# A change to a kernel

A Trainium2 kernel in raw Bass. Each change is traced through the code before it is run; then its result is given, and at the end why.

## The inputs

From the reference program:

~~~python
D_MODEL = 1024
BATCH = 1
SEQ = 256
DEPTH = 2
DEC_BATCH = 8
DEC_SEQ = 8
PAST_LEN = 1024
PAGE_SIZE = 128
N_EVEN = (DEPTH + 1) // 2
N_ODD = DEPTH // 2
D_A = D_MODEL // 2
DH_A = 64
H_A = D_A // DH_A
R_DECAY = 64
R_ICLR = 64
R_GATE = 128
A_PROJ = 3 * D_A + R_DECAY + R_ICLR + R_GATE
GN_EPS = 64e-5
D_B = D_MODEL // 2
H_B = 4
C_B = D_B // H_B
CHUNK = 128
D_C = D_MODEL // 2
H_C = 8
DH_C = D_C // H_C
CONV_W = 4
LRU_C = 8.0
D_D = D_MODEL // 2
H_D = 8
DH_D = D_D // H_D
DILATED = ((128, 1), (512, 4), (2048, 16))
WINDOW_MAX = 2048
ATT_BLOCK = 128
N_BUCKETS = 32
BUCKET_MAX_DIST = WINDOW_MAX
NEG_BIG = -1e30
N_GROUPS = 4
EXP_PER_GROUP = 4
N_EXPERTS = N_GROUPS * EXP_PER_GROUP
TOP_K_INNER = 2
D_EXPERT = 512
NORM_EPS = 1e-6
kernel_name = 'hybrid_rwkv7_gmlp_rglru_dilated_hmoe_step'
~~~

The reference program's inputs, by name, type and shape:

~~~text
x_prompt: float32 [1, 256, 1024]
x_sample: float32 [8, 8, 1024]
state_wkv: float32 [1, 8, 8, 64, 64]
state_shift: float32 [1, 8, 1792]
state_conv: float32 [1, 8, 3, 512]
state_rglru: float32 [1, 8, 512]
cache_k: float32 [1, 8, 1024, 8, 64]
cache_v: float32 [1, 8, 1024, 8, 64]
norm_mix: float32 [2, 1024]
norm_ffn: float32 [2, 1024]
norm_final: float32 [1024]
w_in_even: float32 [1, 1024, 2816]
w_out_even: float32 [1, 1024, 1024]
shift_mu: float32 [1, 1792]
decay_w0: float32 [1, 512]
decay_up: float32 [1, 64, 512]
iclr_a0: float32 [1, 512]
iclr_up: float32 [1, 64, 512]
gate_up: float32 [1, 128, 512]
key_k: float32 [1, 512]
key_a: float32 [1, 512]
bonus_r_k: float32 [1, 8, 64]
lnx_g: float32 [1, 512]
lnx_b: float32 [1, 512]
sgu_norm_g: float32 [1, 512]
sgu_norm_b: float32 [1, 512]
sgu_w: float32 [1, 4, 128, 128]
sgu_b: float32 [1, 4, 128]
w_in_odd: float32 [1, 1024, 2560]
w_out_odd: float32 [1, 1024, 1024]
conv_w: float32 [1, 4, 512]
conv_b: float32 [1, 512]
rgate_w: float32 [1, 8, 64, 64]
rgate_b: float32 [1, 512]
igate_w: float32 [1, 8, 64, 64]
igate_b: float32 [1, 512]
lru_lambda: float32 [1, 512]
rel_bias: float32 [32, 8]
router_group_w: float32 [2, 1024, 4]
router_group_b: float32 [2, 4]
router_expert_w: float32 [2, 1024, 16]
router_expert_b: float32 [2, 16]
exp_w_gate: float32 [2, 16, 1024, 512]
exp_w_up: float32 [2, 16, 1024, 512]
exp_w_down: float32 [2, 16, 512, 1024]
~~~

## The kernel

This version passes the check below. Parts that the changes do not touch are left out, as marked.

~~~python
from contextlib import ExitStack
import concourse.bass as bass
from concourse import mybir
F32 = mybir.dt.float32
F32R = mybir.dt.float32r
ALU = mybir.AluOpType
ACT = mybir.ActivationFunctionType
AX = mybir.AxisListType.X
P = 128
D = 1024
KT = D // P
TP = 256
NB, NS = 8, 8
TS = NB * NS
T = TP + TS
HT = 4
A_TILES = 14
NE = 16
# ... lines 19 to 24 left out
OLD_KEYS = FAR + NEAR
NEG = -1e30
IN0_CHUNKS, OUT_CHUNKS, IN1_CHUNKS, EXPERT_CHUNKS = 11, 4, 10, 6
MOE_CHUNKS = NE * EXPERT_CHUNKS
# ... lines 29 to 74 left out
def decoder_layers(nc, ins, outs, stop=None):
    with ExitStack() as ctx:
# ... lines 77 to 79 left out
        def S(name):
            if name not in made:
                made[name] = ctx.enter_context(nc.semaphore(name))
            return made[name]
        xt = sb("xt", [P, KT, T])
        h32 = sb("h32", [P, KT, T])
        h_hi = sb("h_hi", [P, KT, T], F32R)
        h_lo = sb("h_lo", [P, KT, T], F32R)
        raw = sb("raw", [P, RAW_RING, CHUNK_ELEMS])
        w_hi = sb("w_hi", [P, W_RING, CHUNK_ELEMS], F32R)
        w_lo = sb("w_lo", [P, W_RING, CHUNK_ELEMS], F32R)
        hid = sb("hid", [P, HT, T])
        hid_hi = sb("hid_hi", [P, HT, T], F32R)
        hid_lo = sb("hid_lo", [P, HT, T], F32R)
        consts = sb("consts", [P, NCONST])
        params = sb("params", [P, NPARAM])
        router = sb("router_sb", [P, 2, KT, 20])
        small = sb("small", [P, 380])
        ARENA = 22144
        ARENA_AT = 229344 - 4 * ARENA
        def overlay(name, at, shape, dt):
            return nc.alloc_sbuf_tensor_at(name, shape, dt, offset=ARENA_AT + 4 * at)
        arena = overlay("arena", 0, [P, ARENA], F32)
# ... lines 103 to 108 stand in the diff
            return consts[0:rows, at:at + n]
        def par(name, i):
            return params[:, PCOL[name][0] + i:PCOL[name][0] + i + 1]
        def par_over(name, n, inner):
            at = PCOL[name][0]
            return params[:, at:at + n].unsqueeze(2).broadcast_to((P, n, inner))
        def take(at, *shape, part=P):
            n = 1
            for s in shape:
                n *= s
            assert at + n <= ARENA, (at, n)
            v = arena[0:part, at:at + n]
            if len(shape) == 2:
                return v.rearrange("p (a b) -> p a b", a=shape[0])
            if len(shape) == 3:
                return v.rearrange("p (a b c) -> p a b c", a=shape[0], b=shape[1])
            if len(shape) == 4:
                return v.rearrange("p (a b c d) -> p a b c d", a=shape[0], b=shape[1], c=shape[2])
            return v
        ident, ones, head_ones = const("ident"), const("ones"), const("head_ones")
        lt = small[:, 0:60].rearrange("p (a b) -> p a b", a=3)
# ... lines 130 to 136 left out
        s_root, s_rstd = take(NE * T, T), take(NE * T + T, T)
        logits_ch = s_root[0:20, :]
        gates_ch = s_rstd[0:16, :]
        gate_all = take(0, NE * T)
# ... lines 141 to 179 left out
        def load_chunk(eng, c):
            if RAW_LAST[c] is not None:
                eng.wait_ge(S("w_lo_made"), RAW_LAST[c] + 1)
            eng.dma_start(raw_chunk(c), ins["stream"][c]).then_inc(S(f"raw_loaded{RAW_SLOT[c]}"), 16)
        def split_hi(eng, c):
# ... lines 185 to 189 left out
            eng.activation(hi_slot(W_SLOT[c]), raw_chunk(c), ACT.Copy).then_inc(S("w_hi_made"), 1)
        def split_lo(eng, c):
            if c >= STREAM:
                return
            eng.wait_ge(S("w_hi_made"), c + 1)
            eng.tensor_tensor(lo_slot(W_SLOT[c]), raw_chunk(c), hi_slot(W_SLOT[c]), ALU.subtract).then_inc(S("w_lo_made"), 1)
# ... lines 196 to 204 left out
        def norm_act(eng, i, split, ready=None, between=None):
# ... lines 206 to 212 left out
            eng.activation(s_root, ps[:, 0, 0:T], ACT.Sqrt, bias=eps_norm, scale=1.0 / D).then_inc(S("norm_root"), 1)
            if split:
                norm_split_hi(eng, i)
        def norm_split_hi(eng, i):
            for q in range(2):
                eng.wait_ge(S("norm_h"), KT * i + 4 * (q + 1))
                eng.activation(h_hi[:, 4 * q:4 * q + 4, :], h32[:, 4 * q:4 * q + 4, :], ACT.Copy).then_inc(S("norm_hi"), 1)
# ... lines 220 to 233 left out
        def norm_split_lo(eng, i):
            for q in range(2):
                eng.wait_ge(S("norm_hi"), 2 * i + q + 1)
                eng.tensor_tensor(h_lo[:, 4 * q:4 * q + 4, :], h32[:, 4 * q:4 * q + 4, :],
                                  h_hi[:, 4 * q:4 * q + 4, :], ALU.subtract).then_inc(S("norm_lo"), 1)
        def half_product(eng, bank, slot, m, x_hi, x_lo, k0, start, stop):
            hi, lo = (v(slot).rearrange("p (k n) -> p k n", k=4) for v in (hi_slot, lo_slot))
            cols = slice(P * m, P * m + P)
            for k in range(4):
                eng.matmul(ps[:, bank, 0:T], hi[:, k, cols], x_hi[:, k0 + k, :], start=(start and k == 0), stop=False)
                eng.matmul(ps[:, bank, 0:T], hi[:, k, cols], x_lo[:, k0 + k, :], start=False, stop=False)
                mm = eng.matmul(ps[:, bank, 0:T], lo[:, k, cols], x_hi[:, k0 + k, :], start=False, stop=(stop and k == 3))
            return mm
        def dense_products(eng, at):
# ... lines 248 to 258 left out
            def up(c, e, it=None):
                more = 0 if it is None else 2 * HT * it
                for half in range(2):
                    chunk_ready(c + half, it)
                    for m in range(HT):
                        if e % NE and half == 0:
# ... lines 265 to 267 left out
            def down(c, e, it=None):
                eng.wait_ge(S("hid_lo_made"), e + 1 + (0 if it is None else it))
                for half in range(2):
                    chunk_ready(c + half, it)
                    for m in range(HT):
                        if half and (e + 1) % NE:
                            eng.wait_ge(S("down_added"), 2 * HT * e + m + 1 + (0 if it is None else 2 * HT * it))
                        elif half:
                            eng.wait_ge(S("final_added"), KT * (e // NE) + m + 1)
                        mm = half_product(eng, 4 + m, (c - at + half) % 2, m, hid_hi, hid_lo, 0, True, True)
                        mm.then_inc(S("tile_done"), 1)
            return gate, up, down
        def moe_pe(eng, layer, at):
            ni, e0 = 1 + 2 * layer, NE * layer
# ... lines 282 to 316 left out
        def dense_pe(eng, layer, at):
            ni, e0 = 1 + 2 * layer, NE * layer
# ... lines 319 to 331 left out
            for e in range(NE):
# ... lines 333 to 336 left out
            eng.wait_ge(S("gate_rows"), 16 * layer + NE)
            with eng.Fori(0, NE - 1) as it:
# ... lines 339 to 341 left out
            down(at + MOE_CHUNKS - 2, e0 + NE - 1)
            for name, n in (("turned_route", 4), ("gathered", 8), ("hid_turned", NE), ("moved", 32)):
                eng.sem_inc(S(name), n)
        def moe_act(eng, layer, at, taken):
            ni, e0 = 1 + 2 * layer, NE * layer
# ... lines 347 to 356 left out
            def keep_tokens(n):
# ... lines 358 to 360 left out
                eng.activation(h_tok[0:b - a, i, 512 * half:512 * half + 512], ps[0:b - a, n % 4, :], ACT.Copy).then_inc(S("h_kept"), 1)
# ... lines 362 to 374 left out
        def dense_split_hi(eng, at, c, it=None):
# ... lines 376 to 378 left out
            eng.activation(hi_slot((c - at) % 2), raw_chunk(c), ACT.Copy).then_inc(S("w_hi_made"), 1)
        def dense_split_lo(eng, at, c, it=None):
            eng.wait_ge(S("w_hi_made"), c + 1 + (0 if it is None else EXPERT_CHUNKS * it))
            n = (c - at) % 2
            eng.tensor_tensor(lo_slot(n), raw_chunk(c), hi_slot(n), ALU.subtract).then_inc(S("w_lo_made"), 1)
        def dense_act(eng, layer, at):
            ni, e0 = 1 + 2 * layer, NE * layer
            norm_split_hi(eng, ni)
            def silu(e, it=None):
                if e:
                    eng.wait_ge(S("hid_lo_made"), e + (0 if it is None else it))
                for m in range(HT):
                    eng.wait_ge(S("tile_done"), tile(at + 1 if it is None else at + 5, m) + (0 if it is None else EXPERT_TILES * it))
                    eng.activation(hid[:, m, :], ps[:, m, 0:T], ACT.Silu).then_inc(S("silu_made"), 1)
                    if m % 2:
                        dense_split_hi(eng, at, (at + (2 if e == e0 else 6)) + m // 2, it)
            def hidden(e, it=None):
                eng.wait_ge(S("hid_made"), e + 1 + (0 if it is None else it))
                eng.activation(hid_hi[:, :, :], hid[:, :, :], ACT.Copy).then_inc(S("hid_hi_made"), 1)
            silu(e0)
            dense_split_hi(eng, at, at + 4)
            dense_split_hi(eng, at, at + 5)
            eng.wait_ge(S("gates_back"), layer + 1)
            eng.activation(gates_ch, ps[0:16, 0, 0:T], ACT.Copy).then_inc(S("gates_ch"), 1)
            for e in range(NE):
                eng.wait_ge(S("gate_bc"), 16 * layer + e + 1)
                eng.activation(gate_all[:, T * e:T * e + T], ps[:, 1 + e % 3, 0:T], ACT.Copy).then_inc(S("gate_rows"), 1)
            hidden(e0)
            with eng.Fori(0, NE - 1) as it:
                silu(e0 + 1, it)
# ... lines 409 to 415 stand in the diff
            split_lo(eng, at)
            split_lo(eng, at + 1)
            norm_dve(eng, ni, f"norm_ffn{layer}", False)
            def over(v, m):
                return v.broadcast_to((P, 3, m))
            eng.wait_ge(S("logits_tok"), layer + 1)
            eng.tensor_copy(lt[:, 0:2, :], ps[:, 5, 0:40].rearrange("p (a b) -> p a b", a=2)).then_inc(S("routed"), 1)
            eng.tensor_copy(lt[0:64, 2, :], ps[0:64, 5, 40:60]).then_inc(S("routed"), 1)
            eng.wait_ge(S("routed"), 2 * layer + 2)
            r = [rs[:, i, :].unsqueeze(2) for i in range(12)]
            first4 = const("first")[:, 0:4].unsqueeze(1).broadcast_to((P, 3, 4))
            first16 = const("first")[:, 4:20].unsqueeze(1).broadcast_to((P, 3, 16))
            lg, le = lt[:, :, 0:4], lt[:, :, 4:20]
            next_reads(eng, eng.tensor_reduce(r[0], lg, AX, ALU.max))
            next_reads(eng, eng.tensor_tensor(ra[:, :, 0:4], lg, over(r[0], 4), ALU.is_equal))
            next_reads(eng, eng.tensor_tensor(ra[:, :, 0:4], ra[:, :, 0:4], first4, ALU.mult))
            next_reads(eng, eng.tensor_reduce(r[1], ra[:, :, 0:4], AX, ALU.max))
            next_reads(eng, eng.tensor_tensor(ra[:, :, 0:4], ra[:, :, 0:4], over(r[1], 4), ALU.is_equal))
            eng.tensor_tensor(rb[:, :, 0:4], lg, over(r[0], 4), ALU.subtract).then_inc(S("group_shifted"), 1)
            for i in range(4):
                last = eng.tensor_copy(rc[:, :, 4 * i:4 * i + 4], ra[:, :, i:i + 1].broadcast_to((P, 3, 4)))
            next_reads(eng, last)
            next_reads(eng, eng.tensor_tensor(le, le, rc[:, :, 0:16], ALU.mult))
            next_reads(eng, eng.tensor_scalar(rc[:, :, 0:16], rc[:, :, 0:16], 1.0, -NEG, ALU.subtract, ALU.mult))
# ... lines 440 to 451 left out
            eng.tensor_tensor(r[6], r[3], r[2], ALU.subtract).then_inc(S("pair_shifted"), 1)
# ... lines 453 to 473 left out
        def dense_dve(eng, layer, at):
            ni, e0 = 1 + 2 * layer, NE * layer
# ... lines 476 to 482 left out
            def hidden(e, it=None):
# ... lines 484 to 486 left out
                eng.tensor_tensor(hid[:, :, :], hid[:, :, :], ps[:, 4:8, 0:T], ALU.mult).then_inc(S("hid_made"), 1)
                eng.wait_ge(S("hid_hi_made"), e + 1 + more)
                eng.tensor_tensor(hid_lo[:, :, :], hid[:, :, :], hid_hi[:, :, :], ALU.subtract).then_inc(S("hid_lo_made"), 1)
# ... lines 490 to 492 left out
                    more = 0 if it is None else 2 * HT * it
                    eng.wait_ge(S("tile_done"), tile(at + MOE_CHUNKS - 2 if it is None else at + 6, m) + (0 if it is None else EXPERT_TILES * it))
                    if e > e0 or it is not None:
                        v = 2 * HT * (e - 1) + m + 1
                        if v > 0:
                            eng.wait_ge(S("down_added"), v + more)
                    eng.tensor_tensor(xt[:, m, :], xt[:, m, :], ps[:, 4 + m % HT, 0:T], ALU.add).then_inc(S(done), 1)
                    if m % HT == HT - 1 and c is not None:
                        dense_split_lo(eng, at, c + m // HT, it)
            for c in range(2, 6):
                dense_split_lo(eng, at, at + c)
            eng.wait_ge(S("gate_rows"), 16 * layer + NE)
            gated(e0)
            hidden(e0)
            with eng.Fori(0, NE - 1) as it:
                dense_split_lo(eng, at, at + 6, it)
                dense_split_lo(eng, at, at + 7, it)
                gated(e0 + 1, it)
                add_down(e0, it, at + 8)
                dense_split_lo(eng, at, at + 10, it)
                dense_split_lo(eng, at, at + 11, it)
# ... lines 514 to 520 stand in the diff
            return eng.value_load(flag[0:1, 0:1], min_val=0, max_val=1)
        TOKEN_TILES = ((0, 128), (128, 256), (256, 320))
        flag = small[:, 378:379].bitcast(mybir.dt.int32)
        h_tok = take(0, 3, D)
# ... lines 525 to 533 stand in the diff
        GATE_BANK, UP_BANK, TURN_BANK, DOWN_BANK, MOVE_BANK = 0, 1, 2, 3, 5
        GATHER_BANKS = (7, 5)
        SCATTERED = ((), (0, 1, 2), (3, 4, 5), (6, 7))
        def expert_chunk(at, e):
            return at + (EXPERT_CHUNKS * e - 2 if e else 0)
        def sorted_pe(eng, layer, at):
            e0 = NE * layer
            def product(c, q, bank, between=None):
                xh, xl = x_hi[:, q % 2], x_lo[:, q % 2]
                for n in range(2):
                    eng.wait_ge(S("x_lo_made"), 2 * (4 * layer + q) + n + 1)
                    eng.wait_ge(S("w_lo_made"), c + n + 1)
                    hi, lo = (v(W_SLOT[c + n]).rearrange("p (k n) -> p k n", k=4) for v in (hi_slot, lo_slot))
                    out = ps[:, bank, :]
                    for k in range(4):
                        eng.matmul(out, xh[:, 4 * n + k, :], hi[:, k, :], start=(n == 0 and k == 0), stop=False)
                        eng.matmul(out, xh[:, 4 * n + k, :], lo[:, k, :], start=False, stop=False)
                        mm = eng.matmul(out, xl[:, 4 * n + k, :], hi[:, k, :], start=False, stop=(n == 1 and k == 3))
                    mm.then_inc(S("tile_done"), 4)
                    if n == 0 and between is not None:
                        between()
            def turn(e):
                eng.wait_ge(S("hid_made"), e0 + e + 1)
                if e0 + e:
                    eng.wait_ge(S("hid_lo_made"), e0 + e)
                for f in range(HT):
                    mm = eng.transpose(ps[:, TURN_BANK, P * f:P * f + P], h_tok_hid[:, P * f:P * f + P], ident)
                mm.then_inc(S("hid_turned"), 1)
            def down(c, e):
                eng.wait_ge(S("hid_lo_made"), e0 + e + 1)
                for n in range(2):
                    if e % 4 == 0 and 4 * layer + e // 4:
                        eng.wait_ge(S("y_kept"), 2 * (4 * layer + e // 4 - 1) + n + 1)
                    eng.wait_ge(S("w_lo_made"), c + n + 1)
                    hi, lo = (v(W_SLOT[c + n]).rearrange("p (k n) -> p k n", k=4) for v in (hi_slot, lo_slot))
                    out = ps[:, DOWN_BANK + n, :]
                    for k in range(HT):
                        eng.matmul(out, ht_hi[:, k, :], hi[:, k, :], start=(e % 4 == 0 and k == 0), stop=False)
                        eng.matmul(out, ht_hi[:, k, :], lo[:, k, :], start=False, stop=False)
                        mm = eng.matmul(out, ht_lo[:, k, :], hi[:, k, :], start=False, stop=(e % 4 == 3 and k == HT - 1))
                    mm.then_inc(S("tile_done"), 4)
            def gather(q):
                for half in range(2):
                    if q >= 2:
                        eng.wait_ge(S("down_added"), 2 * HT * e0 + 32 * (q - 2) + 4 * (6, 7)[half])
                    for k in range(4):
                        for i, (a, b) in enumerate(TOKEN_TILES):
                            mm = eng.matmul(ps[:, GATHER_BANKS[half], P * k:P * k + P], h_tok[0:b - a, i, 512 * half + P * k:512 * half + P * k + P],
                                            select[0:b - a, q, i, :], start=(i == 0), stop=(i == 2))
                    mm.then_inc(S("gathered"), 1)
            def scatter(q, ks):
                for k in ks:
                    eng.wait_ge(S("y_kept"), 2 * (4 * layer + q) + k // 4 + 1)
                    if k >= 3 and q == 3:
# ... lines 588 to 595 stand in the diff
                for i, (a, b) in enumerate(TOKEN_TILES):
                    mm = eng.matmul(ps[:, 1 + g, T:PG], select[0:b - a, g, i, :], gates_tok[0:b - a, i, :], start=(i == 0), stop=(i == 2))
                mm.then_inc(S("turned_route"), 1)
            eng.wait_ge(S("h_kept"), 6 * layer + 6)
            eng.wait_ge(S("select_made"), 4 * layer + 1)
            gather(0)
            for g in range(4):
                eng.wait_ge(S("select_made"), 4 * layer + g + 1)
                place_rows(g)
            for e in range(NE):
                q, i = e // 4, e % 4
                c = expert_chunk(at, e)
                if e0 + e:
                    eng.wait_ge(S("silu_made"), HT * (e0 + e))
                product(c, q, GATE_BANK, (lambda: turn(e - 1)) if e else None)
                if e:
                    down(c + 2, e - 1)
                if i == 3 and q < 3:
                    gather(q + 1)
                if e0 + e:
                    eng.wait_ge(S("hid_made"), e0 + e)
                if e == 0:
                    eng.wait_ge(S("route_kept"), 4 * layer + 4)
                product(c + (4 if e else 2), q, UP_BANK)
                if q and i < 3:
                    scatter(q - 1, SCATTERED[i + 1])
            turn(NE - 1)
            down(at + MOE_CHUNKS - 2, NE - 1)
            eng.wait_ge(S("down_added"), 2 * HT * e0 + 96)
            scatter(3, range(KT))
            for name, n in (("gates_back", 1), ("gate_bc", NE)):
                eng.sem_inc(S(name), n)
        def sorted_act(eng, layer, at):
            e0 = NE * layer
            def hid_split(e):
                eng.wait_ge(S("hid_turned"), e0 + e + 1)
                eng.activation(ht_hi, ps[:, TURN_BANK, :].rearrange("p (k n) -> p k n", k=HT), ACT.Copy).then_inc(S("hid_hi_made"), 1)
            def y_keep(q, half):
                c = expert_chunk(at, 4 * q + 4) + 2 if q < 3 else at + MOE_CHUNKS - 2
# ... lines 635 to 641 stand in the diff
                   .then_inc(S("x_hi_made"), 1)
            x_split(0, 0)
# ... lines 644 to 650 stand in the diff
                q, i = e // 4, e % 4
                c = expert_chunk(at, e)
                if e:
                    hid_split(e - 1)
                last = at + MOE_CHUNKS
                todo = [n for n in range(c + 4, c + (10 if e else 8)) if n < last]
                for n in todo[0:1]:
                    split_hi(eng, n)
                eng.wait_ge(S("tile_done"), tiles_through(c + 1))
                eng.activation(h_tok_hid, ps[:, GATE_BANK, :], ACT.Silu).then_inc(S("silu_made"), HT)
                for n in todo[1:3]:
                    split_hi(eng, n)
                if q and i == 0:
                    y_keep(q - 1, 0)
                    y_keep(q - 1, 1)
                for n in todo[3:4]:
                    split_hi(eng, n)
                if q < 3 and i == 3:
                    x_split(q + 1, 0)
                    x_split(q + 1, 1)
                for n in todo[4:]:
                    split_hi(eng, n)
            hid_split(NE - 1)
            y_keep(3, 0)
            y_keep(3, 1)
            for name, n in (("norm_hi", 2), ("gates_ch", 1), ("gate_rows", NE)):
                eng.sem_inc(S(name), n)
        def sorted_dve(eng, layer, at):
            e0 = NE * layer
            def hid_split(e):
                eng.wait_ge(S("hid_hi_made"), e0 + e + 1)
                eng.tensor_tensor(ht_lo, ps[:, TURN_BANK, :].rearrange("p (k n) -> p k n", k=HT), ht_hi, ALU.subtract).then_inc(S("hid_lo_made"), 1)
            def add(q, ks):
                for k in ks:
                    eng.wait_ge(S("moved"), 32 * layer + 8 * q + k + 1)
                    mm = eng.tensor_tensor(xt[:, k, :], xt[:, k, :], ps[:, MOVE_BANK + k % 3, 0:T], ALU.add)
                    if q < 3:
                        mm.then_inc(S("down_added"), 4)
                    else:
                        mm.then_inc(S("final_added"), 1)
            def x_split(q, half):
                eng.wait_ge(S("x_hi_made"), 2 * (4 * layer + q) + half + 1)
# ... lines 693 to 698 stand in the diff
                last.then_inc(S("select_made"), 1)
            x_split(0, 0)
            x_split(0, 1)
            split_lo(eng, at + 2)
            split_lo(eng, at + 3)
            for e in range(NE):
                q, i = e // 4, e % 4
                c = expert_chunk(at, e)
                if e:
                    hid_split(e - 1)
                if q:
# ... lines 710 to 729 stand in the diff
            eng.sem_inc(S("gated"), NE)
        def project_pe(eng, n, at, chunks, free=None):
            for i in range(2 * chunks):
                c = at + i // 2
                if i % 2 == 0:
                    eng.wait_ge(S("w_lo_made"), c + 1)
                if i >= 8:
                    eng.wait_ge(S(f"{n}_taken"), i - 7)
                mm = tile_product(eng, i % 8, W_SLOT[c], i % 2, h_hi, h_lo)
                mm.then_inc(S("tile_done"), 1)
        def out_proj_act(eng, at):
            for c in range(OUT_CHUNKS):
                split_hi(eng, at + c)
        def out_proj_dve(eng, n, at):
            split_lo(eng, at)
            split_lo(eng, at + 1)
            for i in range(KT):
                eng.wait_ge(S("tile_done"), tile(at, i))
                eng.tensor_tensor(xt[:, i, :], xt[:, i, :], ps[:, i, 0:T], ALU.add).then_inc(S(f"{n}_taken"), 1)
                if i in (1, 3):
                    split_lo(eng, at + 2 + i // 2)
# ... lines 751 to 758 left out
        def mix0_act(eng):
# ... lines 760 to 765 left out
            for i in range(2 * IN0_CHUNKS):
                eng.wait_ge(S("tile_done"), tile(AT_IN0, i))
                if i < A_TILES:
# ... lines 769 to 775 left out
                    eng.activation(a, pa, ACT.Copy)
                    eng.activation(b, pb, ACT.Copy).then_inc(S("in0_taken"), 1)
                    v = p_ring[:, i % 4, 257:329].rearrange("p (b s) -> p b s", b=NB)
                    eng.activation(v[:, :, 0:1], shift0[:, i, :].unsqueeze(2), ACT.Copy).then_inc(S("ring_filled"), 1)
# ... lines 780 to 796 left out
            for i in range(3):
                eng.wait_ge(S("vn_turned"), i + 1)
                n = P if i < 2 else TS
                eng.activation(vn_tok[0:n, i, :], ps[0:n, 2 + i, :], ACT.Copy).then_inc(S("vn_tok_made"), 1)
            eng.wait_ge(S("gmlp_made"), HT)
            eng.activation(h_hi[:, 4:8, :], gu, ACT.Copy).then_inc(S("y_hi"), 1)
# ... lines 803 to 818 left out
            eng.activation(h_hi[:, 0:4, :], s1, ACT.Copy).then_inc(S("y_hi"), 1)
        def mix0_dve(eng):
# ... lines 821 to 826 left out
            split_lo(eng, AT_IN0)
            split_lo(eng, AT_IN0 + 1)
            for i in range(A_TILES):
# ... lines 830 to 833 left out
                now, before, to = ring_parts(i, 0), ring_parts(i, 1), prompt_sample(xs[:, i, :])
                eng.tensor_tensor(d[0], before[0], now[0], ALU.subtract)
                eng.tensor_tensor(d[1], before[1], now[1], ALU.subtract).then_inc(S("shift_diff"), 1)
                eng.wait_ge(S("shift_diff"), i + 1)
                eng.scalar_tensor_tensor(to[0], d[0], par("shift_mu", i), now[0], ALU.mult, ALU.add)
                eng.scalar_tensor_tensor(to[1], d[1], par("shift_mu", i), now[1], ALU.mult, ALU.add).then_inc(S("shift_mixed"), 1)
                if i % 2 and i // 2 + 2 < IN0_CHUNKS:
                    split_lo(eng, AT_IN0 + i // 2 + 2)
            for c in range(A_TILES // 2 + 2, IN0_CHUNKS):
                split_lo(eng, AT_IN0 + c)
# ... lines 844 to 851 left out
            eng.tensor_tensor(s1, s2, s1, ALU.subtract).then_inc(S("mix0_vector"), 1)
# ... lines 853 to 855 left out
            next_reads(eng, eng.tensor_tensor(gv, gv, g_rstd.unsqueeze(1).broadcast_to((P, HT, T)), ALU.subtract))
# ... lines 857 to 859 left out
            for j in range(HT):
                last = eng.scalar_tensor_tensor(gv[:, j, :], gv[:, j, :], par("sgu_g", j), g_rstd, ALU.mult, ALU.mult)
# ... lines 862 to 871 left out
            eng.wait_ge(S("y_hi"), 1)
            eng.tensor_tensor(h_lo[:, 4:8, :], gu, h_hi[:, 4:8, :], ALU.subtract).then_inc(S("y_lo"), 1)
# ... lines 874 to 881 left out
            for j in range(HT):
                last = eng.tensor_scalar(s3[:, j, :], s4[:, j, :], 1.0, par("key_a", j), ALU.subtract, ALU.mult)
# ... lines 884 to 914 left out
            eng.wait_ge(S("y_hi"), 2)
            eng.tensor_tensor(h_lo[:, 0:4, :], s1, h_hi[:, 0:4, :], ALU.subtract).then_inc(S("y_lo"), 1)
        sq_gv = take(G0 + 6144, HT, T)
        def mix0_pe(eng):
# ... lines 919 to 956 left out
            eng.wait_ge(S("y_lo"), 1)
# ... lines 958 to 968 left out
            eng.wait_ge(S("y_lo"), 2)
# ... lines 970 to 973 left out
        def half(bank, par, n=64):
            return ps[:, bank + par, 0:HT * n].rearrange("p (j t) -> p j t", j=HT)
        def wkv_group_pe(eng, g):
            rows = P if g < 2 else 64
# ... lines 978 to 997 left out
            a, b = C * parts(g)[0][0], C * parts(g)[0][0] + rows
            for bank, v in ((6, V_T), (7, s4)):
                for j in range(HT):
                    mm = eng.transpose(ps[0:rows, bank, P * j:P * j + P], v[:, j, a:b], ident)
# ... lines 1002 to 1008 left out
            for j in range(HT):
                mm = eng.transpose(ps[0:rows, 2, P * j:P * j + P], K_T[:, j, a:b], ident)
# ... lines 1011 to 1081 left out
        def wkv_group_act(eng, g):
            rows = P if g < 2 else 64
            for i, (bank, to) in enumerate(((6, v_tok), (7, b_tok), (2, k_tok))):
                eng.wait_ge(S("turned"), 3 * g + i + 1)
                eng.activation(to[0:rows, :, :].rearrange("p h v -> p (h v)"), ps[0:rows, bank, :], ACT.Copy).then_inc(S("tok_kept"), 1)
        def wkv_group_dve(eng, g):
            rows = P if g < 2 else 64
            n = 3 if g < 2 else 0
            base = SOLVES[g]
            mask = const("mask_prompt" if g < 2 else "mask_sample", rows)
            over = lambda m, k: m.unsqueeze(1).broadcast_to((rows, HT, k))
# ... lines 1093 to 1097 left out
            sl = lambda v: v[0:rows, :, :]
            q4 = lambda v, par: v[0:rows, HT * par:HT * par + HT, :]
            eng.wait_ge(S("gram"), 3 * g + 1)
            for par in range(2):
                eng.tensor_tensor(q4(gb_m, par), half(0, par, 128)[0:rows], over(mask, 128), ALU.mult).then_inc(S("gram_kept"), 1)
            eng.wait_ge(S("gram_kept"), 4 * g + 2)
            d8 = const("diag8", rows).unsqueeze(1).broadcast_to((rows, 8, 64))
            eye = const("eye64", rows).unsqueeze(1).broadcast_to((rows, 8, 64))
            next_reads(eng, eng.tensor_tensor(sl(dd), gb_m[0:rows, :, 0:64], d8, ALU.mult))
            eng.wait_ge(S("gram"), 3 * g + 2)
            for par in range(2):
                eng.tensor_tensor(q4(ee, par), half(4, par)[0:rows], over(const("low8", rows), 64), ALU.mult)
                for low, name in ((lo16, "low16"), (lo32, "low32"), (lo64, "low64"))[:n]:
                    eng.tensor_tensor(q4(low, par), half(4, par)[0:rows], over(const(name, rows), 64), ALU.mult)
            eng.tensor_tensor(sl(pp), sl(dd), eye, ALU.add).then_inc(S("diag_made"), 1)
            eng.wait_ge(S("gram"), 3 * g + 3)
            for par in range(2):
                eng.tensor_tensor(q4(gk_m, par), half(2, par, 128)[0:rows], over(mask, 128), ALU.mult).then_inc(S("gram_kept"), 1)
            eng.wait_ge(S("gram_kept"), 4 * g + 4)
            next_reads(eng, eng.tensor_tensor(sl(qq), sl(ee), eye, ALU.add))
            def take2(to, bank, add=None):
                for par in range(2):
                    if add is None:
                        last = eng.tensor_copy(q4(to, par), half(bank, par)[0:rows])
                    else:
                        last = eng.tensor_tensor(q4(to, par), q4(to, par), half(bank, par)[0:rows], ALU.add)
# ... lines 1124 to 1150 left out
            for c, o in parts(g):
                r = slice(o, o + 64)
# ... lines 1153 to 1163 left out
                for par in range(2):
                    src = half(0, par)[r] if g < 2 else ps[r, 2, :].rearrange("p (j w t) -> p j w t", j=HT, w=2)[:, :, par, :]
                    last = eng.tensor_tensor(ee[r, HT * par:HT * par + HT, :], dd[r, HT * par:HT * par + HT, :], src, ALU.add)
# ... lines 1167 to 1223 left out
        bias_p, bias_s = take(13952, 8, 384), take(17024, OLD_KEYS + 4 * TS)
        lru_w = take(18304, 2, HT, P)
        conv0, lru0 = take(19328, HT, NB, 3), take(19424, HT, NB)
        count_p, count_s = take(19456, 384), take(19840, OLD_KEYS + 4 * TS)
# ... lines 1228 to 1248 left out
        def load_kv(eng, n):
# ... lines 1250 to 1253 left out
            eng.dma_start(kv[:, n % KV_RING, 0:n_floats], ins[f"{what}_{('far', 'near')[half]}"][b]).then_inc(S(f"kv_loaded{n % KV_RING}"), 16)
# ... lines 1255 to 1262 left out
        def mix1_act(eng):
# ... lines 1264 to 1273 left out
            for i in range(2 * IN1_CHUNKS):
# ... lines 1275 to 1278 left out
                elif i < 8:
                    a, b = xe_parts(j, 0)
                    pa, pb = prompt_sample(src)
                    eng.activation(a, pa, ACT.Copy)
                    eng.activation(b, pb, ACT.Copy).then_inc(S("in1_taken"), 1)
                elif i < 12:
                    eng.activation(q1[:, j, :], src, ACT.Copy, scale=0.125).then_inc(S("in1_taken"), 1)
                else:
                    eng.activation((k1 if i < 16 else v1)[:, j, :], src, ACT.Copy).then_inc(S("in1_taken"), 1)
# ... lines 1288 to 1301 left out
            eng.activation(h_hi[:, 0:4, :], gy, ACT.Copy).then_inc(S("y_hi"), 1)
            eng.wait_ge(S("y_lo"), 3)
            for i in range(3):
                n = P if i < 2 else TS
                eng.wait_ge(S("v1_turned"), i + 1)
                eng.activation(v1_tok[0:n, i, :], ps[0:n, 5 + i, :], ACT.Copy).then_inc(S("v1_tok_made"), 1)
# ... lines 1308 to 1313 left out
            def prompt_turned(h):
                eng.wait_ge(S("p_turned"), h + 1)
                eng.activation(pt_p[h % 2], ps[:, 2 + h % 2, 0:384], ACT.Copy).then_inc(S("p_tok_made"), 1)
# ... lines 1317 to 1326 left out
            def sample_turned(p):
                r = p % 2
                for n, (a, b, rows) in enumerate(((0, 2, P), (2, 6, P), (6, 7, 64))):
                    eng.wait_ge(S("s_turned"), 3 * p + n + 1)
                    eng.activation(pt_s[0:rows, r, a:b, :].rearrange("p a b -> p (a b)"), ps[0:rows, 6 + n % 2, 0:P * (b - a)], ACT.Copy)\
# ... lines 1332 to 1338 left out
            eng.activation(h_hi[:, 4:8, :], q1, ACT.Copy).then_inc(S("y_hi"), 1)
        def mix1_dve(eng):
# ... lines 1341 to 1345 left out
            split_lo(eng, AT_IN1)
            split_lo(eng, AT_IN1 + 1)
# ... lines 1348 to 1358 left out
            next_reads(eng, eng.tensor_scalar(lam[:, 4, :], lam[:, 2, :], 1.0, None, ALU.subtract))
            next_reads(eng, eng.tensor_tensor(lam[:, 4, :], lam[:, 1, :], lam[:, 4, :], ALU.subtract))
# ... lines 1361 to 1367 left out
            split_lo(eng, AT_IN1 + 2)
            split_lo(eng, AT_IN1 + 3)
            split_lo(eng, AT_IN1 + 4)
            for j in range(HT):
                eng.wait_ge(S("in1_taken"), 4 + j + 1)
                eng.wait_ge(S("mix1_vector"), MIX1_VECTOR["xe_lead"])
                to = prompt_sample(xc[:, j, :])
                for tap in range(4):
                    src = xe_parts(j, 3 - tap)
                    for n in range(2):
                        if tap == 0:
                            last = eng.tensor_scalar(to[n], src[n], par("conv_w", j), par("conv_b", j), ALU.mult, ALU.add)
                        else:
                            last = eng.scalar_tensor_tensor(to[n], src[n], par("conv_w", HT * tap + j), to[n], ALU.mult, ALU.add)
                    next_reads(eng, last)
                if j % 2:
                    split_lo(eng, AT_IN1 + 5 + j // 2)
# ... lines 1385 to 1389 left out
            for c in range(7, IN1_CHUNKS):
                split_lo(eng, AT_IN1 + c)
# ... lines 1392 to 1414 left out
            eng.wait_ge(S("y_hi"), 3)
            eng.tensor_tensor(h_lo[:, 0:4, :], gy, h_hi[:, 0:4, :], ALU.subtract).then_inc(S("y_lo"), 1)
            eng.wait_ge(S("y_lo"), 3)
# ... lines 1418 to 1421 left out
            def prompt_max(h):
# ... lines 1423 to 1426 left out
                next_reads(eng, eng.tensor_tensor(score_p[:, r, :], ps[:, r, 0:384], bias_p[:, h, :], ALU.add))
# ... lines 1428 to 1445 left out
            def sample_queries(p):
# ... lines 1447 to 1449 left out
                for bb in range(2):
                    a = TP + NS * (2 * p + bb)
                    last = eng.tensor_tensor(qx[:, r, bb, :, :].rearrange("p j (h q) -> p j h q", h=8),
# ... lines 1453 to 1456 left out
            def sample_max(p):
# ... lines 1458 to 1461 left out
                eng.tensor_tensor(score_s[:, r, 0:FAR], ps[:, 0, 0:FAR], bias_s[:, 0:FAR], ALU.add)
                eng.tensor_tensor(score_s[:, r, FAR:OLD_KEYS], ps[:, 1, :], bias_s[:, FAR:OLD_KEYS], ALU.add)
                last = eng.tensor_tensor(score_s[:, r, OLD_KEYS:OLD_KEYS + TS], ps[:, 2, 0:TS],
                                         bias_s[:, OLD_KEYS + TS * p:OLD_KEYS + TS * p + TS], ALU.add)
# ... lines 1466 to 1489 left out
            eng.wait_ge(S("y_hi"), 4)
            eng.tensor_tensor(h_lo[:, 4:8, :], q1, h_hi[:, 4:8, :], ALU.subtract).then_inc(S("y_lo"), 1)
        def mix1_pe(eng):
# ... lines 1493 to 1549 left out
            def sample_values(p):
                r = p % 2
                eng.wait_ge(S("s_exp"), p + 1)
                for n, (a, b, rows) in enumerate(((0, 2, P), (2, 6, P), (6, 7, 64))):
                    if 3 * p + n >= 2:
                        eng.wait_ge(S("s_tok_made"), 3 * p + (0, 0, 1)[n])
                    for i in range(a, b):
                        mm = eng.transpose(ps[0:rows, 6 + n % 2, P * (i - a):P * (i - a) + P], score_s[:, r, P * i:P * i + rows], ident)
# ... lines 1558 to 1584 left out
            eng.wait_ge(S("y_lo"), 3)
            eng.wait_ge(S("y_lo"), 4)
            project_pe(eng, "out1", AT_OUT1, OUT_CHUNKS)
        def mix1_pool(eng):
            eng.wait_ge(S("bias_loaded"), 64)
            for h in range(8):
                eng.tensor_tensor(bias_p[:, h, :], bias_p[:, h, :], count_p, ALU.add)
            eng.tensor_tensor(bias_s, bias_s, count_s, ALU.add).then_inc(S("biases_made"), 1)
        @block.sync
        def _(eng):
            eng.dma_start(xt[:, :, :], ins["x"]).then_inc(S("x_loaded"), 16)
            for to, name in ((consts[:, :], "consts"), (params[:, :], "params"), (router[:, :, :, :], "router"),
                             (shift0, "shift0"), (lora, "lora"), (sw, "sgu_w"), (sw8, "sgu_w8")):
                eng.dma_start(to, ins[name]).then_inc(S("small_loaded"), 16)
            eng.dma_start(sbias, ins["sgu_bias"].broadcast_to((P, HT, T))).then_inc(S("small_loaded"), 16)
            for c in range(RAW_RING):
                load_chunk(eng, c)
            eng.dma_start(swkv, ins["wkv0"]).then_inc(S("wkv0_loaded"), 16)
            for c in range(RAW_RING, AT_MOE0 + RAW_RING):
                load_chunk(eng, c)
            eng.wait_ge(S("out0_taken"), 1)
            eng.wait_ge(S("states_stored"), 32)
            for c in range(AT_MOE0 + RAW_RING, AT_IN1 + RAW_RING):
                load_chunk(eng, c)
            eng.wait_ge(S("tile_done"), tiles_through(AT_IN1 - 1))
            eng.wait_ge(S("w_lo_made"), AT_IN1)
            for to, name in ((lru_w, "lru_gates"), (conv0, "conv0"), (lru0, "lru0")):
                eng.dma_start(to, ins[name]).then_inc(S("lru_loaded"), 16)
            for to, name in ((bias_p, "bias_prompt"), (bias_s, "bias_sample"), (count_p, "count_prompt"), (count_s, "count_sample")):
                eng.dma_start(to, ins[name]).then_inc(S("bias_loaded"), 16)
            for n in range(KV_RING):
                load_kv(eng, n)
            for c in range(AT_IN1 + RAW_RING, AT_OUT1 + RAW_RING):
                load_chunk(eng, c)
            for n in range(KV_RING, len(KV_UNITS)):
                load_kv(eng, n)
            for c in range(AT_OUT1 + RAW_RING, AT_MOE1 + RAW_RING):
                load_chunk(eng, c)
            eng.wait_ge(S("out1_taken"), 1)
            for c in range(AT_MOE1 + RAW_RING, STREAM):
                load_chunk(eng, c)
            for q in range(2):
                eng.wait_ge(S("norm_h"), 4 * KT + 4 * q + 4)
                eng.dma_start(outs["y"][:, 4 * q:4 * q + 4, :], h32[:, 4 * q:4 * q + 4, :]).then_inc(S("y_stored"), 16)
            eng.wait_ge(S("y_stored"), 32)
        @block.scalar
        def _(eng):
            mix0_act(eng)
            out_proj_act(eng, AT_OUT0)
            moe_act(eng, 0, AT_MOE0, "out0_taken")
            mix1_act(eng)
            out_proj_act(eng, AT_OUT1)
            moe_act(eng, 1, AT_MOE1, "out1_taken")
            norm_act(eng, 4, False, ("final_added", KT))
        @block.vector
        def _(eng):
# ... lines 1641 to 1719 left out
def lay_out(inputs):
# ... lines 1721 to 1725 left out
    x = np.concatenate([g["x_prompt"].reshape(TP, D), g["x_sample"].reshape(TS, D)], 0)
# ... lines 1727 to 1736 left out
    for layer, at in enumerate((AT_MOE0, AT_MOE1)):
        for e in range(NE):
# ... lines 1739 to 1742 left out
            d = at + MOE_CHUNKS - 2 if e == NE - 1 else at + EXPERT_CHUNKS * (e + 1)
# ... lines 1744 to 1783 left out
    a["bias_prompt"] = np.concatenate([full[:, :, 0, :P], full[:, :, 1]], 2)
    m = multiplicity(q - k).reshape(2, P, TP).transpose(1, 0, 2)
    a["count_prompt"] = np.concatenate([m[:, 0, :P], m[:, 1]], 1)
# ... lines 1787 to 1791 left out
    a["bias_sample"] = rel[bucket(np.maximum(dist, 0)), head]
    own = np.concatenate([np.arange(TS)[None] // NS == 2 * p + (r // 64)[:, None] for p in range(4)], 1)
    a["count_sample"] = multiplicity(np.where(np.concatenate([np.ones((P, OLD_KEYS), bool), own], 1), dist, -1))
    for name, rows in (("far", far), ("near", old[FAR:])):
        n = len(rows)
        a[f"k_{name}"] = g["cache_k"][0][:, rows].reshape(NB, n, HT, 2, 64).transpose(0, 3, 4, 2, 1).reshape(NB, P, HT * n)
        a[f"v_{name}"] = g["cache_v"][0][:, rows].reshape(NB, n // P, P, 512).transpose(0, 2, 1, 3).reshape(NB, P, n // P * 512)
# ... lines 1799 to 1801 left out
def gather(o):
    rows = lambda v: v.transpose(2, 1, 0).reshape(v.shape[2], -1)
    y, k, v = rows(o["y"]), rows(o["key"]), rows(o["value"])
    shift, lru = rows(o["shift"]), rows(o["lru"])
    conv = rows(o["conv"])
    wkv_p = o["wkv_p"].reshape(2, 64, HT, 64).transpose(2, 0, 3, 1).reshape(1, 1, 8, 64, 64)
    wkv_s = o["wkv_s"].reshape(2, 64, HT, NB, 64).transpose(3, 2, 0, 4, 1).reshape(1, NB, 8, 64, 64)
    return (y[None, :TP], y[TP:].reshape(NB, NS, D), wkv_p, shift[None, :1], conv[None, None, :3], lru[None, :1],
            k[:TP].reshape(1, 1, TP, 8, 64), v[:TP].reshape(1, 1, TP, 8, 64),
            wkv_s, shift[None, 1:], rows(o["chunk_v"]).reshape(1, NB, NS, 512), conv[3:].reshape(1, NB, 3, 512),
            lru[None, 1:], k[TP:].reshape(1, NB, NS, 8, 64), v[TP:].reshape(1, NB, NS, 8, 64))
def kernel(**inputs):
# ... lines 1814 to 1818 left out
    ins = {n[3:]: nc.dram_tensor(n, v.shape, F32, kind="ExternalInput").ap() for n, v in arrays.items()}
    outs = {n: nc.dram_tensor(f"out_{n}", s, F32, kind="ExternalOutput").ap() for n, s in OUTS.items()}
    decoder_layers(nc, ins, outs)
    r = run_bass_kernel_spmd(nc, [arrays], core_ids=[0])
    return tuple(np.ascontiguousarray(v) for v in gather({n: r.results[0][f"out_{n}"] for n in OUTS}))
~~~

## The check

Each version is built for the chip and then run in the instruction-level simulator with its race detector on. The run must end, and the outputs must be finite and agree with the reference within bounds. A version can fail by a data race, a semaphore race, a deadlock, NaN or inf, wrong values, a read of memory that it has not written, or a refusal by the build. The simulator fills memory that was never written with NaN and refuses most reads of bytes that still belong to an earlier tile.

## Change 1, to the kernel above

~~~diff
--- before.py
+++ after.py
@@ -103,6 +103,7 @@
         hi_more = overlay("hi_more", 5760, [P, MOE_W_RING - W_RING, CHUNK_ELEMS], F32R)
         lo_more = overlay("lo_more", 9856, [P, MOE_W_RING - W_RING, CHUNK_ELEMS], F32R)
         raw_more = overlay("raw_more", 13952, [P, MOE_RAW_RING - RAW_RING, CHUNK_ELEMS], F32)
+        y_parts = overlay("y_parts", 20096, [P, 2, D], F32R)
         ps = ctx.enter_context(nc.psum_tensor("ps", [P, 8, 512], F32))
         def const(name, rows=P):
             at, n = CCOL[name]
@@ -409,7 +410,7 @@
                 for c in range(8, 12):
                     dense_split_hi(eng, at, at + c, it)
                 hidden(e0 + 1, it)
-            for name, n in (("route_kept", 4), ("x_hi_made", 8), ("y_kept", 8)):
+            for name, n in (("route_kept", 4), ("x_hi_made", 8), ("y_hi_kept", 8)):
                 eng.sem_inc(S(name), n)
         def moe_dve(eng, layer, at):
             ni, e0 = 1 + 2 * layer, NE * layer
@@ -514,7 +515,7 @@
                 hidden(e0 + 1, it)
             add_down(e0 + NE - 1)
             eng.sem_inc(S("down_added"), KT)
-            for name, n in (("select_made", 4), ("x_lo_made", 8)):
+            for name, n in (("select_made", 4), ("x_lo_made", 8), ("y_kept", 8)):
                 eng.sem_inc(S(name), n)
         def read_flag(eng, layer):
             eng.wait_ge(S("flag_made"), layer + 1)
@@ -525,9 +526,10 @@
         select = take(3072, 4, 3, P)
         places = take(4608, P)
         h32_flat = h32[:, :, :].rearrange("p a b -> p (a b)")
-        y32 = h32_flat[:, 0:D]
         PG = T + NE
-        placed_rows = h32_flat[:, D:D + 4 * PG]
+        slot_gates = h32_flat[:, 0:4 * NE].rearrange("p (g e) -> p g e", g=4)
+        y_hi, y_lo = y_parts[:, 0, :], y_parts[:, 1, :]
+        slot_rows = [(hid_hi if g < 2 else hid_lo)[:, :, :].rearrange("p a b -> p (a b)")[:, 512 + T * (g % 2):512 + T * (g % 2) + T] for g in range(4)]
         x_hi, x_lo = (v[:, :, :].rearrange("p a b -> p (a b)")[:, 0:2 * D].rearrange("p (r k n) -> p r k n", r=2, k=KT) for v in (h_hi, h_lo))
         h_tok_hid = hid[:, :, :].rearrange("p a b -> p (a b)")[:, 0:512]
         ht_hi, ht_lo = (v[:, :, :].rearrange("p a b -> p (a b)")[:, 0:512].rearrange("p (k n) -> p k n", k=HT) for v in (hid_hi, hid_lo))
@@ -588,8 +590,9 @@
                         eng.wait_ge(S("final_added"), KT * layer + k - 2)
                     elif k >= 3:
                         eng.wait_ge(S("down_added"), 2 * HT * e0 + 32 * q + 4 * (k - 2))
-                    rows = h32_flat[:, D + PG * q:D + PG * q + T]
-                    eng.matmul(ps[:, MOVE_BANK + k % 3, 0:T], y32[:, P * k:P * k + P], rows, start=True, stop=True).then_inc(S("moved"), 1)
+                    out = ps[:, MOVE_BANK + k % 3, 0:T]
+                    eng.matmul(out, y_hi[:, P * k:P * k + P], slot_rows[q], start=True, stop=False)
+                    eng.matmul(out, y_lo[:, P * k:P * k + P], slot_rows[q], start=False, stop=True).then_inc(S("moved"), 1)
             def place_rows(g):
                 for i, (a, b) in enumerate(TOKEN_TILES):
                     eng.transpose(ps[:, 1 + g, a:b], select[0:b - a, g, i, :], ident[0:b - a, 0:b - a])
@@ -635,7 +638,7 @@
                 eng.wait_ge(S("tile_done"), tiles_through(c + half))
                 if q and half == 0:
                     eng.wait_ge(S("moved"), 32 * layer + 8 * q)
-                eng.activation(y32[:, 512 * half:512 * half + 512], ps[:, DOWN_BANK + half, :], ACT.Copy).then_inc(S("y_kept"), 1)
+                eng.activation(y_hi[:, 512 * half:512 * half + 512], ps[:, DOWN_BANK + half, :], ACT.Copy).then_inc(S("y_hi_kept"), 1)
             def x_split(q, half):
                 eng.wait_ge(S("gathered"), 2 * (4 * layer + q) + half + 1)
                 eng.activation(x_hi[:, q % 2, 4 * half:4 * half + 4, :], ps[:, GATHER_BANKS[half], :].rearrange("p (k n) -> p k n", k=4), ACT.Copy)\
@@ -644,7 +647,8 @@
             x_split(0, 1)
             for g in range(4):
                 eng.wait_ge(S("turned_route"), 4 * layer + g + 1)
-                eng.activation(h32_flat[:, D + PG * g:D + PG * g + PG], ps[:, 1 + g, 0:PG], ACT.Copy).then_inc(S("route_kept"), 1)
+                eng.activation(slot_rows[g], ps[:, 1 + g, 0:T], ACT.Copy)
+                eng.activation(slot_gates[:, g, :], ps[:, 1 + g, T:PG], ACT.Copy).then_inc(S("route_kept"), 1)
             split_hi(eng, at + 2)
             split_hi(eng, at + 3)
             for e in range(NE):
@@ -693,6 +697,10 @@
                 k = slice(4 * half, 4 * half + 4)
                 eng.tensor_tensor(x_lo[:, q % 2, k, :], ps[:, GATHER_BANKS[half], :].rearrange("p (k n) -> p k n", k=4), x_hi[:, q % 2, k, :],
                                   ALU.subtract).then_inc(S("x_lo_made"), 1)
+            def y_keep_lo(q, half):
+                eng.wait_ge(S("y_hi_kept"), 2 * (4 * layer + q) + half + 1)
+                cols = slice(512 * half, 512 * half + 512)
+                eng.tensor_tensor(y_lo[:, cols], ps[:, DOWN_BANK + half, :], y_hi[:, cols], ALU.subtract).then_inc(S("y_kept"), 1)
             for g in range(4):
                 for i, (a, b) in enumerate(TOKEN_TILES):
                     last = eng.tensor_scalar(select[0:b - a, g, i, :], places[0:b - a, :], rb[0:b - a, i, 4 + g:5 + g], None, ALU.is_equal)
@@ -710,20 +718,26 @@
                     add(q - 1, SCATTERED[i])
                 last = at + MOE_CHUNKS
                 todo = [n for n in range(c + 4, c + (10 if e else 8)) if n < last]
-                for n in todo[0:4]:
+                for n in todo[0:3]:
+                    split_lo(eng, n)
+                if q and i == 0:
+                    y_keep_lo(q - 1, 0)
+                    y_keep_lo(q - 1, 1)
+                for n in todo[3:4]:
                     split_lo(eng, n)
                 if q < 3 and i == 3:
                     x_split(q + 1, 0)
                     x_split(q + 1, 1)
                 for n in todo[4:5]:
                     split_lo(eng, n)
-                g = D + PG * q + T + e
                 eng.wait_ge(S("silu_made"), HT * (e0 + e + 1))
                 eng.wait_ge(S("tile_done"), tiles_through(c + (5 if e else 3)))
-                eng.scalar_tensor_tensor(h_tok_hid, h_tok_hid, h32_flat[:, g:g + 1], ps[:, UP_BANK, :], ALU.mult, ALU.mult).then_inc(S("hid_made"), 1)
+                eng.scalar_tensor_tensor(h_tok_hid, h_tok_hid, slot_gates[:, q, e:e + 1], ps[:, UP_BANK, :], ALU.mult, ALU.mult).then_inc(S("hid_made"), 1)
                 for n in todo[5:]:
                     split_lo(eng, n)
             hid_split(NE - 1)
+            y_keep_lo(3, 0)
+            y_keep_lo(3, 1)
             add(3, range(KT))
             eng.sem_inc(S("down_added"), 32)
             eng.sem_inc(S("norm_lo"), 2)
~~~

### Trace

1. The hunks, in order.
- `y_parts` overlay: arena words 20096 to 20096 + 2·1024 = 22144, F32R.
- Dense ACT tail: increments `y_hi_kept` by 8 in place of `y_kept`.
- Dense DVE tail: adds `y_kept` by 8.
- Views: `y32` and `placed_rows` go. `slot_gates` is h32 words 0..64; `y_hi`, `y_lo` are halves of `y_parts`; `slot_rows[g]` lies in `hid_hi`/`hid_lo` words 512..1152.
- `scatter`: two F32R matmuls into `MOVE_BANK + k % 3`, the second increments `moved`.
- `y_keep` (ACT): writes `y_hi`, increments `y_hi_kept`.
- Route copy (ACT): `slot_rows[g]`, then `slot_gates`, which increments `route_kept`.
- `y_keep_lo` (DVE): reads the down bank and `y_hi`, writes `y_lo`, increments `y_kept`.
- DVE loop: split order around `y_keep_lo`; gate operand is `slot_gates[:, q, e:e + 1]`; tail gains `y_keep_lo(3, ·)`.

2. Space. The end 22144 equals `ARENA`, so the allocation grows by nothing. Does it overlap `raw_more` at 13952? Chunks are 4·512 = 2048 words. The ring sizes are in lines left out; three extra slots would end at 20096 exactly. No finding can rest on this. Within the MoE, `h_tok`, `select` and `places` end at word 4736, below the new buffer.

3. `slot_rows` bounds: g odd ends at 512 + 320 + 320 = 1152, and `hid_hi` has 4·320 = 1280 words per partition. `ht_hi` and `ht_lo` use 0..512, so there is no overlap. The values are transposed select entries from `is_equal`, 0 or 1, which F32R rounding leaves alone. Both scatter operands are F32R, written through F32R views by ACT and DVE.

4. `route_kept` now follows two ACT writes, with the increment only on the second. ScalarE's queue is strict FIFO by the Trainium skill's TensorE page. PE waits `route_kept` for `4 * layer + 4` at e = 0, before the first UP product. DVE reads `slot_gates` after waiting on that product's `tile_done`. The gate at row (q, e) equals the former column T + e of block q. That address agrees.

5. Semaphore totals. Sorted: `y_keep` runs 4 quarters × 2 halves = 8 on `y_hi_kept`, and `y_keep_lo` gives 8 on `y_kept`. Dense: 8 on each. In layer 1 `y_keep_lo(0, 0)` waits for 2·4 + 1 = 9, which is right on either layer-0 path. Each semaphore now has one engine incrementing it.

6. Could the new order block? Take e = 4 (q = 1, i = 0). DVE does `hid_split(3)`, giving `hid_lo_made`; PE `down(c + 2, 3)` then finishes once its weights are split. ACT does todo[0:1], silu, todo[1:3], then `y_keep(0, ·)` on that down's `tile_done`. DVE does todo[0:3] and waits `y_hi_kept` 1 and 2. The weights of that down are chunks c+2 and c+3, below todo's start at c+4, so they were split before. PE's next need of `y_kept` is `down` of expert 4, issued at e = 5, after DVE's copies. At e = 8 and 12 the order is the same. At the end, `hid_split(15)` precedes `y_keep_lo(3, ·)`, then `add(3, ...)`. No cycle appears.

7. Reuse of `y_hi`, `y_lo` inside a layer. `y_keep(q, 0)` waits `moved` for `32 * layer + 8 * q`, all scatters of quarter q−1, before writing. `y_lo` follows through `y_hi_kept`. The down bank is released by `y_kept`, which fires after both readers: ACT reads first, then DVE after `y_hi_kept`, so the two never share the bank at once. Scatter waits `y_kept`, which implies both parts.

8. The new bytes' neighbours outside the MoE. The buffer was moved from h32 into arena words 20096..22144, so who else writes there? Printed: `count_p, count_s = take(19456, 384), take(19840, OLD_KEYS + 4 * TS)`. In `sample_max`, columns `FAR:OLD_KEYS` take all of `ps[:, 1, :]`, so NEAR is 512 and OLD_KEYS exceeds 512. With 4·TS = 256, `count_s` runs from 19840 to at least 20608. The score tiles (six of 128 and one of 64 = 832 = OLD_KEYS + 64) give OLD_KEYS = 768 and an end of 20864. `y_hi` is 20096..21120. So words 20096..20864 are shared by `count_s` and `y_hi`.

9. Does something order the `count_sample` DMA after layer 0's last use of `y_hi`? The sync queue waits `S("tile_done"), tiles_through(AT_IN1 - 1)` and `S("w_lo_made"), AT_IN1`, then issues `lru_w`, `conv0`, `lru0`, `bias_p`, `bias_s`, `count_p`, `count_s`. The first wait is satisfied by PE's last layer-0 down product. `w_lo_made` is satisfied earlier still, since that product waits for its weights.
Layer 0's last `y_hi` use comes after that same point. ACT's `y_keep(3, 1)` itself waits `tiles_through(c + half)` with c = at + MOE_CHUNKS − 2, thus the last MoE chunk, the same `tile_done` value. It then writes `y_hi` columns 512..1024, words 20608..21120. PE then runs `scatter(3, range(KT))`, which reads all of `y_hi` after `y_kept`.

10. Is there a later gate on sync? Between the tile wait and the `count_s` DMA only `dma_start` lines with no waits stand. The preceding `load_chunk` calls wait at most on `w_lo_made`. No line there waits on `moved`, `final_added`, `y_kept` or `y_hi_kept`. Before the change the late y data lay in h32, which this DMA does not touch; the MoE arena users that remain, such as the rings, are finished at that wait.
So the DMA write into `count_s` is unordered with ACT's `y_hi` write and with PE's scatter reads. This holds whenever the layer-0 sorted branch runs, which the 128-row group slots suggest for 320 tokens over four groups (80 on average). The branch choice itself lies in lines left out.

11. Layer 1 has no such later arena DMA printed: after `out1_taken` sync loads chunks and stores from h32. The fault is confined to the layer 0 to mixer 1 boundary.

12. Ranking. Semaphore counts, `slot_rows`, gates and issue order hold. The overlap of steps 8 to 10 is an unordered write/write and write/read in SBUF, reported by the race detector whatever the timing. If bytes did collide, wrong values would follow, but the race comes first. The forecast is a data race between the `count_sample` load and `y_hi`.

Verdict before the run: it fails with a data race (chance of passing: 5 in 100).

### Result

The version failed with a data race.

~~~text
RaceCondition: Single-core race (core 0)
WRITE(arena_49) without proper synchronization with prior op READ(y_parts_53) which is DVE instruction #560, but this WRITE is only synchronized with DVE instructions through #559. The current op is SDMA packets on HWDGE queue of SP (qSPDynamicHW) engines 0,1,2,3,4,5,6,7,8,9,10,11,12,13,14,15 (#130 on engine 0).
Prior Instruction I-3203 : DVE TensorTensor wait:S[y_hi_kept]>=7 out=[dt.float32r@y_parts_53_set+1024:[[2048, 128], [1, 512]]] in=[dt.float32@ps_set+1536:[[4096, 128], [1, 512]], dt.float32r@y_parts_53_set:[[2048, 128], [1, 512]]] op=AluOpType.subtract  update:S[y_kept]++1
Current Instruction I-299 :  SP DMACopy out=[dt.float32@arena_49_set+19840:[[22144, 128], [1, 1024]]] in=[dt.float32@in_count_sample_set:[[1024, 128], [1, 1024]]] queue=qSPDynamicHW mode=Copy oob_is_err=True cce_op=AluOpType.bypass single_packet=False ant_dge_precooked=True  update:S[bias_loaded]+=16
~~~

## Trying a fix

Steps 8 to 10 found this: the SP copy of `in_count_sample` to arena 19840 covers `y_hi` from 20096. The prior op is the DVE read in `y_keep_lo(3, 0)`, `y_hi_kept` >= 2·3 + 1 = 7, instruction #560. Sync must wait until layer 0's scatters are added.

~~~diff
--- before.py
+++ after.py
@@ -1623,4 +1623,5 @@
             eng.wait_ge(S("tile_done"), tiles_through(AT_IN1 - 1))
             eng.wait_ge(S("w_lo_made"), AT_IN1)
+            eng.wait_ge(S("final_added"), KT)
             for to, name in ((lru_w, "lru_gates"), (conv0, "conv0"), (lru0, "lru0")):
                 eng.dma_start(to, ins[name]).then_inc(S("lru_loaded"), 16)
~~~

The eighth `final_added` follows DVE's `y_keep_lo` reads and its wait for the last `moved`, so ACT's writes and PE's reads of `y_hi` and `y_lo` also precede the load. Layer 0 supplies KT increments in the sorted branch and likely in the dense one, and needs no load queued behind the wait, so no deadlock should arise. The remaining risk is a left-out mixer 1 user of words 20096 to 22144 that meets layer 1's new writes, or values outside the bounds. Chance of passing: 84 in 100.

The patched version passed the check.

The pass confirms the missing order in the simulator; the patched version was not run on a chip. The wait cures the race but orders more than needed: the `lru_w`, `conv0`, `lru0`, bias and `count_p` loads touch no word of `y_parts`, yet they now wait for layer 0's scatters too. Where the KV loads land is in lines left out. "Sync must wait until layer 0's scatters are added" is too strong: `moved` at 32 suffices. The dense count was guessed from left-out lines, and the run took the sorted branch in layer 0, so the pass does not show that the new wait ends in the dense one.

## Why change 1 failed

A load into reused words has to be ordered after the last compute instruction that reads the old data, not only after the product that feeds it. The message shows this for one reader, the DVE subtract; the Trainium skill's page "Trainium Architecture — The Big Picture" calls unsynchronised concurrent access to the same memory a real hazard. Before the change the same sync waits were enough for these data, because they lay in `h32`, which this load does not touch. A chip could overwrite `y_hi` before the scatter reads it (not run).

The trace in hindsight. Steps 8 to 10 decided it. Step 10 named the ACT write and the PE reads as the unordered accesses; the message reports a third one at the same place, a DVE read.

Step 6 is false where it says "PE's next need of `y_kept` is `down` of expert 4, issued at e = 5". At e = 4, q = 1 and i = 0, so `scatter(q - 1, SCATTERED[i + 1])` runs k = 0, 1, 2 and waits for `y_kept` 1. DVE gives that after `hid_split(3)`, before its silu wait, so no cycle follows. Step 10 is also inexact where it puts only `dma_start` lines between the tile wait and the `count_s` DMA: the `w_lo_made` wait that step 9 lists stands there too, but it orders none of the last quarter's accesses to `y_hi`.

Step 10's branch choice rested on left-out lines; the message shows that the sorted branch ran in layer 0. The patched version's pass also bears out step 11 for the simulated run.

To carry over. When a buffer moves into a shared overlay, list every other tenant of its new words, later DMA loads included, and check that the wait before each load covers the buffer's last reader, not only the last product that feeds it.
